# A change to a kernel

A Trainium2 kernel in Tile. Each change is traced through the code before it is run; then its result is given, and at the end why.

## The inputs

From the reference program:

~~~python
D_MODEL = 1024
BATCH = 1
SEQ = 128
DEPTH = 1
DEC_BATCH = 1
DEC_SEQ = 1024
PAST_LEN = 128
GRID_W = 64
S5_WIDTH = 512
S5_GROUP = 16
S5_GROUPS = S5_WIDTH // S5_GROUP
S5_STATE = 64
FFT_WIDTH = D_MODEL - S5_WIDTH
FFT_GROUPS = 4
FFT_GROUP = FFT_WIDTH // FFT_GROUPS
N_BRANCH = 2
IN_WIDTH = S5_WIDTH + FFT_WIDTH + N_BRANCH * D_MODEL
_FF_RAW = -(-8 * D_MODEL // 3)
D_FF = -(-_FF_RAW // 256) * 256
N_MOD = 6
EPS = 1e-6
kernel_name = "hybrid_s5_fnet_flow_step"
_drawn_inputs = setup_inputs
def setup_inputs(seed: int = 0) -> dict:
    key = jax.random.key(seed)
    ks = iter(jax.random.split(key, 40))
    f32 = jnp.float32
    D, G, P, H = D_MODEL, S5_GROUPS, S5_STATE, S5_GROUP
    def nrm(shape, scale):
        return jax.random.normal(next(ks), shape, f32) * scale
    lam_im_base = jnp.pi * jnp.arange(P, dtype=f32)
    return {
        "x_prompt": nrm((BATCH, SEQ, D), 1.0),
        "x_sample": nrm((DEC_BATCH, DEC_SEQ, D), 1.0),
        "state_s5": nrm((DEC_BATCH, DEPTH, 2, 2, G, P), 0.5),
        "c": nrm((DEC_BATCH, D), 1.0),
        "c_ctx": nrm((D,), 1.0),
        "norm1_g": 1.0 + nrm((DEPTH, D), 0.02),
        "norm2_g": 1.0 + nrm((DEPTH, D), 0.02),
        "w_ada": nrm((DEPTH, D, N_MOD * D), 0.5 * D ** -0.5),
        "b_ada": nrm((DEPTH, N_MOD * D), 0.01),
        "w_in": nrm((DEPTH, D, IN_WIDTH), D ** -0.5),
        "s5_lambda_re": -0.5 + nrm((DEPTH, 2, G, P), 0.01),
        "s5_lambda_im": lam_im_base + nrm((DEPTH, 2, G, P), 0.01),
        "s5_log_step": jax.random.uniform(next(ks), (DEPTH, 2, G), f32,
                                          math.log(1e-3), math.log(1e-1)),
        "s5_b_re": nrm((DEPTH, 2, G, P, H), (2 * H) ** -0.5),
        "s5_b_im": nrm((DEPTH, 2, G, P, H), (2 * H) ** -0.5),
        "s5_c_re": nrm((DEPTH, 2, G, H, P), P ** -0.5),
        "s5_c_im": nrm((DEPTH, 2, G, H, P), P ** -0.5),
        "s5_d": nrm((DEPTH, S5_WIDTH), 1.0),
        "w_glu": nrm((DEPTH, S5_WIDTH, S5_WIDTH), S5_WIDTH ** -0.5),
        "b_glu": nrm((DEPTH, S5_WIDTH), 0.01),
        "w_proj_s5": nrm((DEPTH, S5_WIDTH, D), S5_WIDTH ** -0.5),
        "w_proj_fft": nrm((DEPTH, FFT_WIDTH, D), FFT_WIDTH ** -0.5),
        "w_out": nrm((DEPTH, D, D), D ** -0.5),
        "w_ffn_gate": nrm((DEPTH, D, D_FF), D ** -0.5),
        "w_ffn_up": nrm((DEPTH, D, D_FF), D ** -0.5),
        "w_ffn_down": nrm((DEPTH, D_FF, D), D_FF ** -0.5),
        "final_norm_g": 1.0 + nrm((D,), 0.02),
    }
def setup_inputs(seed=0):
    import zlib
    import numpy as np
    out = dict(_drawn_inputs(seed))
    spreads = {}
    factors = {'norm1_g': 8.499,
     'norm2_g': 8.0,
     'b_ada': 3.057,
     's5_lambda_re': 20.035,
     's5_c_re': 3.328,
     's5_c_im': 3.293,
     'w_glu': 2.888,
     'b_glu': 64.0,
     'final_norm_g': 7.606}
    for name, (base, spread) in spreads.items():
        noise = np.random.default_rng([zlib.crc32(name.encode()), seed]).standard_normal(out[name].shape)
        drawn = base * np.exp(spread * noise) if base else spread * noise
        out[name] = __import__('jax').numpy.asarray(drawn.astype(out[name].dtype))
    for name, factor in factors.items():
        out[name] = (out[name] * factor).astype(out[name].dtype)
    return out
~~~

## The kernel

This version passes the check below. Parts that the changes do not touch are left out, as marked.

~~~python
import math
from contextlib import ExitStack
import numpy as np
import concourse.bass as bass
import concourse.tile as tile
from concourse import mybir
from concourse._compat import with_exitstack
F32 = mybir.dt.float32
F32R = mybir.dt.float32r
I32 = mybir.dt.int32
AF = mybir.ActivationFunctionType
ALU = mybir.AluOpType
PSUM = bass.MemoryType.PSUM
DRAM = bass.MemoryType.DRAM
D = 1024
NS = 1024
NP = 128
TOK = NS + NP
CH = 384
NCH = TOK // CH
NSV = "SSSVVVSSS"
KT = D // 128
FF = 2816
NF = FF // 128
G, P, H = 32, 64, 16
T = 8
CP, CS = NP // T, NS // T
CC = CP + CS
GQ = 4
GU = 8
NB = G // GQ
# ... lines 32 to 35 left out
NSG = 4
NW = 3
# ... lines 38 to 40 left out
NWH = 6
# ... lines 42 to 55 left out
def tile_flow_step(ctx: ExitStack, tc: tile.TileContext, a, o):
    nc = tc.nc
    V, S, PL, PE, SY = nc.vector, nc.scalar, nc.gpsimd, nc.tensor, nc.sync
    def open_pool(name, bufs=1, side="left", space=None):
        kw = {} if space is None else {"space": space}
        if space is DRAM:
            return tc.alloc_tile_pool(name=name, bufs=bufs, **kw)
        return tc.alloc_tile_pool(name=name, bufs=bufs, side=side, reuse_waits="tile", **kw)
    dram = open_pool("dram", space=DRAM)
    cst = open_pool("cst")
    wr = open_pool("wr")
# ... lines 67 to 71 left out
    def load(pool, name, src, shape, tag=None, dt=F32, eng=None, bufs=None):
        t = pool.tile(shape, dt, tag=tag or name, name=name, bufs=bufs)
        (eng or SY).dma_start(out=t, in_=src)
        return t
    def f32(ap):
        return ap.bitcast(F32)
    def half(src, name, eng=None, pool=None, bufs=4):
        w = (pool or wr).tile([128, 2, 512], F32R, tag="wh", bufs=bufs, name="wh_" + name)
        S.copy(out=w[:, 0], in_=src)
        (eng or PL).tensor_tensor(w[:, 1], src, f32(w[:, 0]), ALU.subtract)
        return w
    def weight(src, name, eng=None, pool=None):
        st = wr.tile([128, 1024], F32, tag="ws", bufs=2, name="ws_" + name)
        SY.dma_start(out=st, in_=src)
# ... lines 86 to 107 left out
    S.activation(out=cs[:, :, 0:2], in_=cT, func=AF.Silu)
# ... lines 109 to 112 left out
        S.activation(out=t, in_=v, func=AF.Sqrt)
        V.reciprocal(out=r, in_=t)
# ... lines 115 to 123 left out
                box["ps"] = aux_tile(f"ada{b}")
# ... lines 125 to 139 left out
    def ada_vec(pool, mod, kk, get, gain=None):
        def done(bb, mp):
# ... lines 142 to 151 left out
            else:
                V.scalar_tensor_tensor(res, pm3, 1.0,
                                       gain[:, 4 * bb:4 * bb + 4].unsqueeze(2).to_broadcast([128, 4, 2]),
                                       ALU.add, ALU.mult)
        return [st for bb in range(2)
                for st in ada_steps(pool, 2 * mod + bb, kk, get, lambda mp, bb=bb: done(bb, mp))]
    def ada_rows(pool, mod, kk, get, put):
        selb = load(pool, "selb", a["selb"], [128, 256])
        def done(b, mp):
            for g in range(2):
                ps = aux_tile(f"gps{mod}_{b}{g}")
                PE.matmul(ps, selb[:, 128 * g:128 * g + 128], mp, start=True, stop=True)
                put(g, 512 * b, ps)
        return [st for bb in range(2)
                for st in ada_steps(pool, 2 * mod + bb, kk, get, lambda mp, bb=bb: done(bb, mp))]
    def wa_ring(pool, kk, bufs):
        return lambda name: pool.tile([128, kk, 512], F32, tag="wa", bufs=bufs, name=name)
    ab0 = open_pool("ab0")
    pwa = open_pool("pwa")
    pSt = open_pool("pSt")
# ... lines 172 to 183 left out
    def norm_tr(t, ii=range(3)):
        if ii[0] == 0:
            xnT.append(pa.tile([128, KT, CH], F32, tag="xnT", bufs=3, name=f"xnT{t}"))
        for i in ii:
            tt = 3 * t + i
            for hh in range(2):
                ps = mm_tile(f"tr{tt}_{hh}")
# ... lines 191 to 195 left out
                if hh:
                    S.copy(out=dst, in_=src)
                else:
                    V.tensor_copy(dst, src)
    hs = [ab0.tile([128, 2, KT, CH], F32R, tag=f"h{t}", name=f"h{t}") for t in range(2)]
    def h_split(t, k, eng):
        src, hi, lo = xnT[t][:, k, :], hs[t][:, 0, k, 0:CH], hs[t][:, 1, k, 0:CH]
        S.copy(out=hi, in_=src)
        last[t] = eng.tensor_tensor(lo, src, f32(hi), ALU.subtract).ins
# ... lines 205 to 208 left out
    def h_chunk(t, ks=range(KT)):
        if t == 2 and ks[0] == 0:
            hs.append(abc.tile([128, 2, KT, CH + 2], F32R, tag="h2", name="h2"))
            S.copy(out=hs[2][:, 0, :, CH:CH + 2], in_=mods[0])
            V.tensor_tensor(hs[2][:, 1, :, CH:CH + 2], mods[0], f32(hs[2][:, 0, :, CH:CH + 2]), ALU.subtract)
        runs = [(0, CH, 0)] if t < 2 else [(0, 256, 0), (256, CH, 1)]
        for k in ks:
            for (c0, c1, g) in runs:
                V.tensor_scalar(xnT[t][:, k, c0:c1], xnT[t][:, k, c0:c1], mods[1][:, k, g:g + 1], None, ALU.mult)
# ... lines 218 to 220 left out
    g1T = cst.tile([128, KT], F32, tag="g1T", name="g1T")
# ... lines 222 to 227 left out
    def mmh(ps, w, t, k, first, last):
        w, wsl = w[k // 4], slice(128 * (k % 4), 128 * (k % 4) + 128)
        ps, hi, lo = ps[:, 0:CH + 2 * (t == 2)], hs[t][:, 0, k, :], hs[t][:, 1, k, :]
# ... lines 231 to 233 left out
    def proj_half(w, t, name, hf, ps=None):
        ps = ps or mm_tile(name)
        for k in range(4 * hf, 4 * hf + 4):
            mmh(ps, w, t, k, k == 0, k == KT - 1)
        return ps
    pwu = open_pool("pwu", side="right")
    pw = open_pool("pw", side="right")
    uss = {}
    for q in (1, 0, 3, 2):
        uss[q] = pw.tile([128, T, CC], F32, tag=f"us{q}", name=f"us{q}")
    def evac_u(q, t, ps):
        us = uss[q]
        if t < 2:
            S.copy(out=us[:, ::-1, CP + 48 * t:CP + 48 * t + 48], in_=ps[:, 0:CH].rearrange("p (c s) -> p s c", s=T))
# ... lines 248 to 250 left out
        S.activation(out=us[:, ::-1, CP + 96:CC], in_=ps[:, 0:256].rearrange("p (c s) -> p s c", s=T),
                     func=AF.Identity, bias=ub[:, 0:1])
        S.activation(out=us[:, ::-1, 0:CP], in_=ps[:, 256:CH].rearrange("p (c s) -> p s c", s=T),
                     func=AF.Identity, bias=ub[:, 1:2])
        V.tensor_scalar(us[:, :, CP:CP + 96], us[:, :, CP:CP + 96], ub[:, 0:1], None, ALU.add)
# ... lines 256 to 258 left out
        SY.dma_start(out=sel2, in_=a["sel2"])
        SY.dma_start(out=g1T, in_=a["g1T"])
# ... lines 261 to 264 left out
    def load_s5():
        for n_, z in (("log_step", "lst"), ("lam_re", "lre"), ("lam_im", "lim")):
            sp[z] = load(pSt, z, a[n_], [128, G])
    def proj_unit(w, t, name):
        ps = mm_tile(name)
        for k in range(KT):
            mmh(ps, w, t, k, k == 0, k == KT - 1)
        return ps
    def u_unit(q, t):
        evac_u(q, t, proj_unit(wu[q], t, f"u{q}_{t}"))
# ... lines 275 to 307 left out
    def st(name, shape, bufs=None):
        return pS.tile(shape, F32, tag=name, name=name, bufs=bufs)
    def tt_(name, shape=(128, G), bufs=None):
# ... lines 311 to 315 left out
    def vexp(x, out, nm):
        n_, r_, p_, e_ = tt_(nm + "n"), tt_(nm + "r"), tt_(nm + "p"), tt_(nm + "e")
        i_ = pSt.tile([128, G], I32, tag=nm + "i", name=nm + "i")
        PL.tensor_scalar(n_, x, 1.4426950408889634, 12582912.0, ALU.mult, ALU.add)
        PL.tensor_scalar(n_, n_, 12582912.0, None, ALU.subtract)
# ... lines 321 to 336 left out
    PL.tensor_scalar(n_, n_, 12582912.0, None, ALU.subtract)
# ... lines 338 to 361 left out
    Ak = tt_("Ak", (128, 2, 9, G))
    Fk = tt_("Fk", (128, 2, T, G))
    t1 = tt_("t1", (128, 2, 8, G))
    t2 = tt_("t2", (128, 2, 8, G))
    fin, h0 = st("fin", [128, 2, G]), st("h0", [128, 2, G])
    s1_, s2_ = fin.unsqueeze(2), h0.unsqueeze(2)
# ... lines 368 to 371 left out
    def cmul(out, x, br, bi, n, t1=t1, t2=t2):
        sh = [128, 2, n, G]
        PL.tensor_tensor(t1[:, :, 0:n], x, br.unsqueeze(1).unsqueeze(1).to_broadcast(sh), ALU.mult)
        PL.tensor_tensor(t2[:, :, 0:n], x, bi.unsqueeze(1).unsqueeze(1).to_broadcast(sh), ALU.mult)
        PL.tensor_tensor(out[:, 0], t1[:, 0, 0:n], t2[:, 1, 0:n], ALU.subtract)
# ... lines 377 to 379 left out
    fr2 = st("f", [128, 2, G])
# ... lines 381 to 383 left out
    V.reciprocal(out=den, in_=q1)
# ... lines 385 to 387 left out
    PL.tensor_scalar(nr, Ak[:, 0, 1, :], 1.0, None, ALU.subtract)
# ... lines 389 to 392 left out
    PL.tensor_tensor(fr2[:, 0], q1, den, ALU.mult)
    PL.tensor_tensor(q1, ni, lre, ALU.mult)
    PL.tensor_tensor(q2, nr, lim, ALU.mult)
    PL.tensor_tensor(q1, q1, q2, ALU.subtract)
    PL.tensor_tensor(fr2[:, 1], q1, den, ALU.mult)
    fA = st("fA", [128, 2, NB, T, GQ])
    cmul(Fk, Ak[:, :, 0:8], fr2[:, 0], fr2[:, 1], T)
    Aw = st("Aw", [128, 2, T, G])
    NL = 7
    Sg = st("Sg", [128, 3, NL, G])
# ... lines 403 to 407 left out
    g2T = load(cst, "g2T", a["g2T"], [128, KT])
    SY.dma_start(out=h0, in_=a["h0"])
    dq = load(pS, "dq", a["dq"], [128, 8])
    eyeq = load(pS, "eyeq", a["eyeq"], [128, H])
    def in_unit(j0, nm, piece, out, func):
        for f in range(2):
            w = weight(a["w_in"][j0 + f], f"{nm}{f}", eng=V)
            sh = psh.tile([128, 2], F32, tag="sh", bufs=2, name=f"sh{f}_{nm}")
            for t in (2, 0, 1):
                ps, dst = proj_unit(w, t, f"{nm}{f}_{t}"), piece(f, t)
                if t == 2:
                    S.copy(out=sh, in_=ps[:, CH:CH + 2])
# ... lines 420 to 424 left out
    Ud, Kd, Yd = [], [], []
# ... lines 426 to 432 left out
    with tc.issue_after(last[1]):
        V.tensor_copy(Aw[0:64], Ak[0:64, :, 1:9])
        V.tensor_copy(Aw[64:128], Ak[64:128, :, 8:0:-1])
        for ri in range(2):
            for rows, ts in ((slice(0, 64), slice(None)), (slice(64, 128), slice(None, None, -1))):
                V.tensor_copy(fA[rows, ri], Fk[rows, ri, ts].rearrange("p t (q g) -> p q t g", g=GQ))
    pSt.release()
    pwa.release()
    abc = open_pool("abc")
    psh = open_pool("psh")
    ft = psh.tile([128, 6, 128], F32, tag="ft", name="ft")
    fad = dram.tile([NB * T, 3, GQ, 128], F32, tag="fad", name="fad")
# ... lines 445 to 447 left out
    S.copy(out=ft[:, 0:2], in_=ps_[:, 0:256])
    S.activation(out=ft[:, 2:4], in_=ps_[:, 256:512], func=AF.Copy, scale=-1.0)
    S.copy(out=ft[:, 4:6], in_=ps_[:, 256:512])
    for b in range(2):
        for z in range(3):
            SY.dma_start(out=fad[32 * b:32 * b + 32, z], in_=ft[:, 2 * z + b])
    h_chunk(2)
    u_unit(3, 1)
    u_unit(2, 2)
    u_unit(3, 2)
    u_unit(0, 2)
    u_unit(1, 2)
    for q in range(4):
        ud = dram.tile([T, H, GU * CC], F32, tag=f"ud{q}", name=f"ud{q}")
        SY.dma_start(out=ud.rearrange("s h (g c) -> (h g) s c", g=GU), in_=uss[q])
        Ud.append(ud)
        Yd.append(dram.tile([T, H, GU * CC], F32, tag=f"yd{q}", name=f"yd{q}"))
    for q in range(NB):
        Kd.append(dram.tile([H, GQ, 240], F32, tag=f"kd{q}", name=f"kd{q}"))
# ... lines 467 to 480 stand in the diff
                                          ap=[[n3, T], [0, H], [1, n3]]))
        Bt = q5.tile([128, 2, GQ * 128], F32, tag="Bt", bufs=2, name=f"Bt{q}")
# ... lines 483 to 495 stand in the diff
        def bp(par, ri):
            return par[:, ri].unsqueeze(2).to_broadcast(sh)
        def v4(t, ri):
# ... lines 499 to 524 stand in the diff
            for v, cs_ in ((2, slice(0, 112)), (0, slice(112, 128)), (1, slice(128, 240))):
                for ri in range(2):
                    for g4 in range(4):
# ... lines 528 to 534 stand in the diff
                                        ps[:, 112:128], ALU.mult, ALU.add).ins
        kd = Kd[q]
        for g4 in range(4):
            SY.dma_start(out=kd[:, g4::4, :], in_=KX[32 * g4:32 * g4 + 16])
        Tm = q5.tile([128, GQ, 128], F32, tag="T", bufs=2, name=f"T{q}")
        win = bass.AP(tensor=kd.tensor, offset=kd.offset,
                      ap=[[16, T], [GQ * 240, H], [240, GQ], [1, 128]])
        SY.dma_start(out=Tm, in_=win)
        with tc.issue_after(i_):
            V.tensor_tensor(Gt, FA_[:, 0:1].to_broadcast([128, 2, GQ * 128]), Bt, ALU.mult)
# ... lines 545 to 555 stand in the diff
            for g0 in range(0, GQ, 2):
                ng = 2
                ps = aux_tile(f"v{q}_{ri}{g0}")
                for g in range(ng):
                    PE.matmul(ps[:, CC * g:CC * g + CC], Win[:, ri, 128 * (g0 + g):128 * (g0 + g) + 128],
                              U[:, g0 + g, :], start=True, stop=True)
                v = ps[:, 0:CC * ng].rearrange("p (g c) -> p g c", g=ng)
                xg = X[:, ri, g0:g0 + ng]
                S.copy(out=xg[0:64, :, 1:CC + 1], in_=v[0:64])
                S.copy(out=xg[64:128, :, CP + 1:CC + 1], in_=v[64:128, :, CC - 1:CP - 1:-1])
                S.copy(out=xg[64:128, :, 1:CP + 1], in_=v[64:128, :, CP - 1::-1])
        def step(lv, dst, src):
            m = dst.shape[3]
            shp = [128, 2, GQ, m]
            A, B = (q5.tile([128, 2, GQ, CC // 2], F32, tag=f"{z}{q % 2}", name=f"{z}{q}_{lv}_{m}")[:, :, :, 0:m] for z in ("ta", "tb"))
            V.tensor_tensor(A, src, Sc[:, 0, lv, gs].unsqueeze(1).unsqueeze(3).to_broadcast(shp), ALU.mult)
            V.tensor_tensor(B, src, Sg[:, :, lv, gs].unsqueeze(3).to_broadcast(shp), ALU.mult)
            V.tensor_tensor(dst, dst, A, ALU.add)
            V.tensor_tensor(dst, dst, B[:, ::-1], ALU.add)
        for lv in range(4):
            d = 1 << lv
            step(lv, X[:, :, :, 2 * d:CC + 1:2 * d], X[:, :, :, d:CC + 1 - d:2 * d])
        V.tensor_copy(fin[:, :, gs], X[:, :, :, CP])
        V.tensor_copy(X[:, :, :, CP], h0[:, :, gs])
        for lv in range(4, 7):
            d = 16 << (lv - 4)
            step(lv, X[:, :, :, CP + d:CC:16], X[:, :, :, CP:CC - d:16])
        for lv in (3, 2, 1, 0):
            d = 1 << lv
            step(lv, X[:, :, :, 3 * d:CC + 1:2 * d], X[:, :, :, 2 * d:CC + 1 - d:2 * d])
        return U, X
    def s5_out(q, W, Tm, U, X):
        Xo = q5.tile([128, 2, GQ, CC], F32, tag="Xo", name=f"Xo{q}")
        S.copy(out=Xo[0:64], in_=X[0:64, :, :, 0:CC])
        S.copy(out=Xo[64:128, :, :, 0:CP], in_=X[64:128, :, :, CP - 1::-1])
        S.copy(out=Xo[64:128, :, :, CP:CC], in_=X[64:128, :, :, CC - 1:CP - 1:-1])
        ys = q5.tile([128, GQ, CC], F32, tag="gty", name=f"ys{q}")
        for g0 in range(0, GQ, 2):
            ng = 2
            ps = aux_tile(f"y{q}_{g0}")
            for g in range(ng):
                gg = g0 + g
                pg = ps[:, CC * g:CC * g + CC]
                PE.matmul(pg, Tm[:, gg, :], U[:, gg, :], start=True, stop=False)
                PE.matmul(pg, W[:, 0, 128 * gg:128 * gg + 128], Xo[:, 0, gg, :], start=False, stop=False)
                PE.matmul(pg, W[:, 1, 128 * gg:128 * gg + 128], Xo[:, 1, gg, :], start=False, stop=True)
            S.copy(out=ys[:, g0:g0 + ng, :], in_=ps[:, 0:CC * ng].rearrange("p (g c) -> p g c", g=ng))
        u0 = GQ * q % GU
        SY.dma_start(out=Yd[GQ * q // GU].rearrange("s h (g c) -> (s h) g c", g=GU)[:, u0:u0 + GQ, :], in_=ys)
    SG = []
    UF = []
    def gate(p):
        fu, j0 = (AF.Sigmoid, 8 + 2 * p) if p < 8 else (AF.Identity, 2 * p - 12)
        dst = [dram.tile([128, TOK], F32, tag=f"ind{j0 + f}", name=f"ind{j0 + f}") for f in range(2)]
        (SG if p < 8 else UF).extend(dst)
        def piece(f, t):
            return q5.tile([128, CH], F32, tag="sg", bufs=NSG, name=f"in{j0 + f}_{t}")
        in_unit(j0, f"g{p}", piece, lambda f, t, t_: S.dma_start(out=dst[f][:, CH * t:CH * t + CH], in_=t_), fu)
# ... lines 614 to 624 stand in the diff
            gate(ORD[q])
        if q == NB - 1:
            for p in ORD[NB:]:
                gate(p)
        s5_out(q, pre[q][0], pre[q][2], *run_[q])
        if q < NB - 2:
# ... lines 631 to 636 stand in the diff
        return pf.tile([128, TOK], F32, tag="uf", bufs=NUF, name=f"uf{g}")
    Fq = load(pf, "Fq", a["fF"], [128, 128])
    uft = [uf_tile(g) for g in range(2)]
    for g in range(2):
        SY.dma_start(out=uft[g], in_=UF[g])
    Ct = [load(pf, f"Ct{i}", a["fC"][i], [128, 258]) for i in range(4)]
    St = [load(pf, f"St{i}", a["fS"][i], [128, 257]) for i in range(4)]
    c512 = load(pf, "c512", a["f512"], [1, 258])
    C1 = load(pf, "C1", a["fC1"], [128, 128])
    S1 = load(pf, "S1", a["fS1"], [128, 128])
    VPc = pf.tile([128, 5, 256], F32, tag="VPc", name="VPc")
    VPs = pf.tile([128, 5, 256], F32, tag="VPs", name="VPs")
    VPn = pf.tile([128, 5, 4], F32, tag="VPn", name="VPn")
    V5c = pf.tile([1, 260], F32, tag="V5c", name="V5c")
    V.memset(VPs, 0.0)
    u512 = pf.tile([128, 4], F32, tag="u512", name="u512")
    def fft_rows(g):
        uf = uft[g]
        ue = pf.tile([128, 512], F32, tag="ue", bufs=2, name=f"ue{g}")
        uo = pf.tile([128, 512], F32, tag="uo", bufs=2, name=f"uo{g}")
        V.tensor_tensor(ue[:, 1:512], uf[:, 1:512], uf[:, 1023:512:-1], ALU.add)
        V.tensor_tensor(uo[:, 1:512], uf[:, 1:512], uf[:, 1023:512:-1], ALU.subtract)
# ... lines 659 to 662 left out
        for lt in range(4):
            rows = slice(256 * (lt % 2) + lt // 2, 256 * (lt % 2) + 256, 2)
            PE.matmul(pv[:, 65 * lt:65 * lt + 65], ue[:, rows], Fq[:, 0:65], start=True, stop=True)
            PE.matmul(pv[:, 260 + 63 * lt:323 + 63 * lt], uo[:, rows], Fq[:, 65:128], start=True, stop=True)
# ... lines 667 to 670 left out
        S.copy(out=VPc[:, 0:4, 64 * g:64 * g + 64], in_=pe4[:, :, 0:64])
        V.tensor_copy(VPn[:, 0:4, g:g + 1], pe4[:, :, 64:65])
        V.tensor_copy(VPs[:, 0:4, 64 * g + 1:64 * g + 64], po4)
        S.copy(out=VPc[:, 4, 64 * g:64 * g + 64], in_=pp[:, 0:64])
        V.tensor_copy(VPn[:, 4, g:g + 1], pp[:, 64:65])
        V.tensor_copy(VPs[:, 4, 64 * g + 1:64 * g + 64], pp[:, 65:128])
        S.copy(out=V5c[:, 64 * g:64 * g + 64], in_=pp[0:1, 128:192])
# ... lines 678 to 684 left out
    psh.release()
    abc.release()
    ab0.release()
    pz = open_pool("pz")
# ... lines 689 to 703 left out
    S.copy(out=nod, in_=nb[0:4, 0:256])
    S.copy(out=ny[:, 256:257], in_=na[0:4, 256:257])
    V.tensor_tensor(ny[:, 0:256], na[0:4, 0:256], nod, ALU.add)
    V.tensor_tensor(ny[:, 512:256:-1], na[0:4, 0:256], nod, ALU.subtract)
    S.copy(out=ny[:, 516:644], in_=nb[0:4, 256:384])
    for p in range(2):
        cs_ = slice(128 * p, 128 * p + 128)
        ev, od, oo, pp = mm_tile(f"ev{p}"), mm_tile(f"od{p}"), mm_tile(f"oo{p}"), aux_tile(f"fp{p}")
        for h in range(2):
            PE.matmul(od[:, 0:256], VPc[:, 2 + h, cs_], Ct[2 + h][:, 0:256], start=(h == 0), stop=(h == 1))
        for h in range(2):
            PE.matmul(oo[:, 0:255], VPs[:, h, cs_], St[h][:, 1:256], start=(h == 0), stop=(h == 1))
        for h in range(2):
            PE.matmul(oo[:, 255:511], VPs[:, 2 + h, cs_], St[2 + h][:, 1:257], start=(h == 0), stop=(h == 1))
        for h in range(2):
            PE.matmul(ev[:, 0:257], VPc[:, h, cs_], Ct[h][:, 0:257], start=(h == 0), stop=False)
        PE.matmul(ev[:, 0:257], V5c[:, cs_], c512[:, 0:257], start=False, stop=True)
        PE.matmul(pp[:, 0:128], VPc[:, 4, cs_], C1, start=True, stop=True)
        PE.matmul(pp[:, 128:256], VPs[:, 4, cs_], S1, start=True, stop=True)
        osb = pf.tile([128, 640], F32, tag="osb", bufs=1, name=f"osb{p}")
        S.copy(out=osb[:, 0:256], in_=od[:, 0:256])
        S.copy(out=osb[:, 256:511], in_=oo[:, 0:255])
        S.copy(out=osb[:, 512:640], in_=pp[:, 128:256])
        V.tensor_tensor(slo[:, 1:256], oo[:, 255:510], osb[:, 256:511], ALU.add)
        V.tensor_tensor(shi[:, 1:256], oo[:, 255:510], osb[:, 256:511], ALU.subtract)
        V.tensor_copy(slo[:, 256:257], oo[:, 510:511])
        V.tensor_tensor(alo[:, 0:256], ev[:, 0:256], osb[:, 0:256], ALU.add)
        V.tensor_tensor(ahi, ev[:, 0:256], osb[:, 0:256], ALU.subtract)
        V.tensor_copy(alo[:, 256:257], ev[:, 256:257])
        dp = pf.tile([128, 2, 644], F32, tag="dp", bufs=2, name=f"dp{p}")
        for v, op in ((0, ALU.subtract), (1, ALU.add)):
# ... lines 735 to 737 left out
        def emit_yf(kt, v):
# ... lines 739 to 741 left out
            for dst, src in segs:
                S.copy(out=dst[:, 0], in_=src)
                PL.tensor_tensor(dst[:, 1], src, f32(dst[:, 0]), ALU.subtract)
# ... lines 745 to 751 left out
        def tile(self, shape, dt, tag, bufs, name):
            t_ = pf.tile([128, 512], F32, tag={"adab": "uo", "modp": "ue"}[tag], bufs=2, name=name)
            return t_[0:1] if tag == "adab" else t_
# ... lines 755 to 760 left out
    pg = open_pool("pg", side="right")
# ... lines 762 to 764 left out
    for q in range(4):
        zt = pg.tile([128, T, CC], F32, tag="zt", bufs=2, name=f"zt{q}")
        SY.dma_start(out=zt, in_=Yd[q].rearrange("s h (g c) -> (h g) s c", g=GU))
        S.activation(out=z32[:, q, 0:NS].rearrange("p (c s) -> p s c", s=T), in_=zt[:, :, CP:CC],
                     func=AF.Gelu_apprx_tanh)
        S.activation(out=z32[:, q, NS:TOK].rearrange("p (c s) -> p s c", s=T), in_=zt[:, :, 0:CP],
                     func=AF.Gelu_apprx_tanh)
        for t in range(NCH):
            zs = z32[:, q, CH * t:CH * t + CH]
            S.copy(out=zc[t][:, 0, q], in_=zs)
            V.tensor_tensor(zc[t][:, 1, q], zs, f32(zc[t][:, 0, q]), ALU.subtract)
    wgl = [weight(a["w_glu"][jj], f"glu{jj}") for jj in range(2)]
    for t in range(NCH):
        z2.append(pz.tile([128, 2, 4, CH], F32R, tag="z", bufs=4, name=f"z2_{t}"))
        for j in range(4):
            ps = mm_tile(f"glu{j}_{t}")
            for k in range(4):
                c0 = 512 * (j % 2) + 128 * k
                mm3(ps[:, 0:CH], wgl[j // 2], c0, zc[t], (slice(None), k, slice(None)),
                    k == 0, k == 3)
            sgz = pg.tile([128, CH], F32, tag="sgz", bufs=2, name=f"sgz{j}_{t}")
            S.activation(out=sgz, in_=ps[:, 0:CH], func=AF.Sigmoid, bias=bglu[:, j:j + 1])
            V.tensor_tensor(sgz, sgz, z32[:, j, CH * t:CH * t + CH], ALU.mult)
            S.copy(out=z2[t][:, 0, j], in_=sgz)
            V.tensor_tensor(z2[t][:, 1, j], sgz, f32(z2[t][:, 0, j]), ALU.subtract)
    pg.release()
    pf.release()
    pgb = open_pool("pgb", side="right")
    gb2_ = pgb.tile([128, 2, D], F32, tag="gb", name="gb2")
    gb2 = [gb2_[:, 0], gb2_[:, 1]]
    pm0 = open_pool("pm0", side="right")
    pM = open_pool("pM", side="right")
    mc = [[pm0.tile([128, KT, CH], F32R, tag=f"m0{v}", name=f"m0{v}") for v in "ab"]]
    for t in range(1, NCH):
        m_ = pM.tile([128, 2, KT, CH], F32R, tag=f"m{t}", name=f"m{t}")
        mc.append([m_[:, 0], m_[:, 1]])
    get_wa = wa_ring(pM, 2, 2)
    pm_ = open_pool("pm", side="right")
# ... lines 803 to 808 left out
    g5d = dram.tile([2, D], F32, tag="g5d", name="g5d")
    def put2(g, c0, ps):
        S.copy(out=gb2[g][:, c0:c0 + 512], in_=ps)
    bg += ada_rows(pm_, 2, 2, get_wa, put2)
    def proj_pair(j):
        nonlocal nsl
        w = weight(a["w_pj"][j], f"pj{j}")
        for t in range(NCH):
            cs_ = slice(CH * t, CH * t + CH)
            sl = []
            for v in range(2):
                sl.append(sgc[:, nsl % 8, :])
                nsl += 1
                SY.dma_start(out=sl[v], in_=SG[8 * v + j][:, cs_])
            p1_, p2_ = mm_tile(f"p1_{j}_{t}"), mm_tile(f"p2_{j}_{t}")
            for k in range(4):
                mm3(p1_[:, 0:CH], w, 128 * k, z2[t], (slice(None), k, slice(None)),
                    k == 0, k == 3)
            for k in range(4):
                mm3(p2_[:, 0:CH], w, 512 + 128 * k, yf, (slice(None), k, cs_),
# ... lines 829 to 833 left out
            if j == KT - 1 and t == NCH - 1:
                V.tensor_copy(hi, sl[0])
            else:
                S.copy(out=hi, in_=sl[0])
            V.tensor_tensor(lo, sl[0], f32(hi), ALU.subtract)
            for _ in range(1 + (nsl % 12 != 0) * XBG):
                if bg:
                    bg.pop(0)()
    for j in range(KT):
        proj_pair(j)
    run(bg)
    pm_.release()
    pz.release()
    wr.release()
    wr = open_pool("wrB")
    pTA = open_pool("pTA")
    TA = pTA.tile([128, 5 * TW], F32R, tag="TA", name="TA")
    psp.release()
    psp = pst_ = open_pool("psB", space=PSUM)
    TAv = TA.rearrange("p (t v b k c) -> p t v b k c", t=5, v=2, b=7, k=4)
    x1d = dram.tile([9, 128, D], F32, tag="x1d", name="x1d")
    pss, xns = {}, {}
    pss_ = open_pool("pss")
    HK = (0, 0, 1, 1, 2, 1, 1, 0)
    def weight_ws(src, name, n=1024):
        st = wr.tile([128, n], F32, tag="ws", bufs=NWS, name="ws_" + name)
        SY.dma_start(out=st, in_=src)
        return st
    def split(src, name, eng=None, pool=None):
        w = (pool or wr).tile([128, 2, src.shape[-1]], F32R, tag="wh", bufs=6 if pool else NWH, name="wh_" + name)
# ... lines 864 to 876 stand in the diff
                    p = pss[t][i][n]
                    PE.matmul(p, mc[t][0][:, k, ts_], w[n][:, 0], start=(k == 0), stop=False)
                    PE.matmul(p, mc[t][0][:, k, ts_], w[n][:, 1], start=False, stop=False)
                    PE.matmul(p, mc[t][1][:, k, ts_], w[n][:, 0], start=False, stop=(k == KT - 1))
            for _ in range(HK[k]):
                if hooks:
                    hooks.pop(0)()
    scr = {}
    def scratch(pool, t):
        if t == 0:
            scr[0] = [pool.tile([128, KT * CH], F32, tag=f"m0{v}", name=f"scr0{v}") for v in "ab"]
        else:
            s_ = pool.tile([128, 2 * KT * CH], F32, tag=f"m{t}", name=f"scr{t}")
            scr[t] = [s_[:, 0:KT * CH], s_[:, KT * CH:]]
    def slot(t, i, n=1):
        return scr[t][i // 3][:, 1024 * (i % 3):1024 * (i % 3 + n)]
    HBS = (0, 0, 0, 0, 1, 0, 2, 0, 3)
    XS = (2, 0, 2, 2, 1, 0, 2, 0, 2)
    def out_norm(t):
        A, X = {}, {}
# ... lines 897 to 899 left out
        def load_x(i):
            tt = 3 * t + i
            X[i] = slot(XS[tt], 3) if XS[tt] < 2 else wr.tile([128, D], F32, tag="fsA", name=f"xr{tt}")
            SY.dma_start(out=X[i], in_=a["x"][128 * tt:128 * tt + 128, :])
        def evac(i):
            tt = 3 * t + i
            for n in range(2):
                ns = slice(512 * n, 512 * n + 512)
# ... lines 908 to 911 left out
        for i in range(3):
            tt = 3 * t + i
            x, xn = X[i], A[i]
            for n in range(2):
                ns = slice(512 * n, 512 * n + 512)
# ... lines 917 to 925 left out
    def h2_hooks(t):
        hbs = {}
        def half(i, hh):
# ... lines 929 to 952 left out
            if hh == 1:
                V.tensor_tensor(hb[:, 4], hb[:, 0], hb[:, 1], ALU.subtract)
                V.tensor_tensor(hb[:, 6], hb[:, 2], hb[:, 0], ALU.subtract)
                V.tensor_tensor(hb[:, 5], hb[:, 2], hb[:, 4], ALU.subtract)
                V.tensor_tensor(hb[:, 7], hb[:, 5], hb[:, 3], ALU.subtract)
                if tt == 5:
                    late.append(lambda: store(hb, tt))
                else:
                    store(hb, tt)
        def store(hb, tt):
            tv = TAv[:, tt] if tt < 5 else subs["B"][0][:, tt - 5]
            S.copy(out=tv[:, 0], in_=hb[:, 1:8])
            for eng, b0, b1 in ((V, 0, 4), (PL, 4, 7)) if tt < 6 else ((V, 0, 5), (PL, 5, 7)):
                eng.tensor_tensor(tv[:, 1, b0:b1], hb[:, b0 + 1:b1 + 1], f32(tv[:, 0, b0:b1]), ALU.subtract)
# ... lines 967 to 975 left out
    pM.release()
    pT = open_pool("pT", side="right")
# ... lines 978 to 982 left out
    psp.release()
    B11, B22, B21, T1, T2, T3, T4 = range(7)
    ffd = dram.tile([NF, 128, TOK], F32, tag="ffd", name="ffd")
# ... lines 986 to 988 left out
    def open_sub(s, pools, tpool, tag=None):
# ... lines 990 to 993 left out
        if tag:
            t_ = tpool.tile([128, KT * CH], F32, tag=tag, name="fst" + s)
# ... lines 996 to 1002 left out
    LO, HI = slice(0, 512), slice(512, 1024)
# ... lines 1004 to 1010 left out
    def ffn_unit(p, kind, which, hooks=()):
        hooks = list(hooks)
        gate_ = kind == "g"
        src = a["w_g"] if gate_ else a["w_u"]
# ... lines 1015 to 1025 left out
        s1 = wr.tile([128, 512], F32, tag="S1", name="s1_" + nm)
# ... lines 1027 to 1031 left out
        def product(w, tb, z):
            for s in which:
                tv, nt, _ = subs[s]
# ... lines 1035 to 1037 left out
                for k in range(4):
                    ks = slice(128 * k, 128 * k + 128)
# ... lines 1040 to 1043 left out
            if hooks:
                with ExitStack() as es:
                    for i_ in ev.values() if p else ():
                        es.enter_context(tc.issue_after(i_))
                    hooks.pop(0)()
        def ve(*x):
            ev["V"] = V.tensor_tensor(*x).ins
        def sc(**x):
            ev["S"] = S.copy(**x).ins
# ... lines 1053 to 1066 left out
        h = split(a11, nm + "a11", le(0))
        PL.tensor_tensor(s1, a21, a22, ALU.add)
        PL.tensor_tensor(a21, a21, a11, ALU.subtract)
        PL.tensor_tensor(a11, s1, a11, ALU.subtract)
        product(h, B11, "Z")
        each(lambda s, b, t, fs: sc(out=t[:, 0], in_=b["Z"]))
        h = split(a11, nm + "s2", le(1))
        product(h, T2, "W")
        each(lambda s, b, t, fs: ve(t[:, 0], t[:, 0], b["W"], ALU.add))
        h = split(a21, nm + "s3", le(2))
        product(h, T3, "X")
        each(lambda s, b, t, fs: ve(t[:, 1], t[:, 0], b["X"], ALU.subtract))
        h = split(s1, nm + "s1", le(3))
# ... lines 1080 to 1082 left out
        h = split(a12, nm + "a12", le(4))
        PL.tensor_tensor(a12, a12, a11, ALU.subtract)
        product(h, B21, "Z")
        put(0, 1, "Z")
        h = split(a22, nm + "a22", le(5))
        product(h, T4, "X")
        each(lambda s, b, t, fs: ve(t[:, 2], t[:, 0], b["X"], ALU.subtract))
        put(1, 1, 2)
        h = split(a12, nm + "s4", le(6))
# ... lines 1092 to 1094 left out
        if not gate_:
            for s in which:
                _, nt, c0 = subs[s]
                st_ = dict(out=ffd[2 * p:2 * p + 2, :, c0:c0 + 128 * nt].rearrange("f p c -> p f c"),
                           in_=fsl[s].rearrange("p f t e c -> p f (t e c)"))
                if p == NF // 2 - 1:
                    last_st.append(st_)
# ... lines 1102 to 1105 left out
    ps1 = open_pool("psF1", space=PSUM)
    pst_ = open_pool("psT", space=PSUM, side="right")
    open_sub("A", {z: ps1 for z in "ZWXY"}, wr)
    def ada5():
        pa_ = [pst_.tile([128, 512], F32, tag="ad", bufs=2, name=f"ad{b}") for b in range(2)]
        box = {}
        def slot_(name):
            return wr.tile([128, 2, 512], F32, tag="wh", bufs=NWH, name=name)
# ... lines 1114 to 1126 left out
        def rows():
            mp, rw = slot_("mp5"), slot_("row5")
            for b in range(2):
                S.copy(out=mp[:, b], in_=pa_[b])
                ps = pst_.tile([128, 512], F32, tag="ad", bufs=2, name=f"ad5r{b}")
                PE.matmul(ps[0:2], sel2, mp[:, b], start=True, stop=True)
                S.copy(out=rw[0:2, b], in_=ps[0:2])
            SY.dma_start(out=g5d.rearrange("g (b c) -> g b c", b=2), in_=rw[0:2])
        return [bias] + [lambda b=b, hh=hh: step(b, hh) for b in range(2) for hh in range(4)] + [rows]
    hk, no = h2_hooks(2), (lambda: None)
    a5 = ada5()
    def take(n, h=None):
        st_ = [a5.pop(0) for _ in range(n)]
# ... lines 1140 to 1147 left out
    pst_.release()
    ps2 = open_pool("psF2", space=PSUM)
    open_sub("B", {z: ps2 for z in "ZWXY"}, pm0, "m0a")
    ad = {m: dram.tile([7, 128, 2, 512], F32, tag=f"ad{m}", name=f"ad{m}") for m in range(STD[0])}
    stg = pm0.tile([128, 3, 2, 512], F32R, tag="m0b", name="stg")
    nstg = 0
    def a_steps(m):
        a_ = {f"{f}{z}": ra[m][:, f, h] for f in range(2) for z, h in (("L", LO), ("H", HI))}
        def comb(out, x, y, op=ALU.subtract):
            V.tensor_tensor(a_[out], a_[x], a_[y], op)
        def p6():
            comb("0H", "0H", "1H", ALU.add)
            comb("0L", "0H", "0L")
        def one(ki):
            nonlocal nstg
            src = a_[dict(P1="0L", P2="1L", P6="0L", P7="0L", P4="1H", P5="0H", P3="1L")[KEYS[ki]]]
            st_ = stg[:, nstg % 3]
            nstg += 1
            S.copy(out=st_[:, 0], in_=src)
            V.tensor_tensor(st_[:, 1], src, f32(st_[:, 0]), ALU.subtract)
# ... lines 1168 to 1171 left out
        p7a, p7b = (lambda: comb("1L", "1L", "0L")), (lambda: comb("0L", "1H", "0L"))
# ... lines 1173 to 1184 left out
    ps2.release()
    ps1.release()
    pss_.release()
    pTA.release()
# ... lines 1189 to 1196 left out
    AT, BT, PT, raws, araw, wraw = {}, {}, {}, {}, {}, {}
    pR = pE = pW = None
    def ringed(kind, shape, dt, tag, n, tag2, n2, name):
# ... lines 1200 to 1203 left out
        return wr.tile(shape, dt, tag=tag, bufs=n, name=name)
# ... lines 1205 to 1210 left out
    def split2(w, src, eng=None):
        S.copy(out=w[:, 0], in_=src)
# ... lines 1213 to 1255 left out
        SY.dma_start(out=pr, in_=ffd[2 * m:2 * m + 2][:, :, NS:TOK].rearrange("f p c -> p f c"))
# ... lines 1257 to 1270 left out
            B = wr.tile([128, 2, 512], F32R, tag="wh" if ki < 6 else "ftA", bufs=NWH if ki < 6 else 1, name=f"B0{key}")
# ... lines 1272 to 1274 left out
        BT[m, key] = split2(B, bsrc, V)
# ... lines 1276 to 1281 left out
        BT[m, (k, n)] = split2(b_new(f"B{m}{k}{n}"), bsrc, V)
    def bank(z, name):
        return psp.tile([128, 2, 512], F32, tag=z, name=name)
    def prods(ps, terms, first, last=True):
# ... lines 1286 to 1290 left out
    def prod(ps, ms, key, r, first):
        for p in range(2):
            c0 = 256 * r + 128 * p
            prods(ps[:, p], [(AT[m, key][:, :, c0:c0 + 128], BT[m, key]) for m in ms], first)
    def prodp(ps, ms, key, f, first, stop=True):
# ... lines 1296 to 1299 left out
    def add_to(dst, ps, first=False):
# ... lines 1301 to 1304 left out
    def block(bi, step):
# ... lines 1306 to 1309 left out
        U = [bank("Z", f"U0{bi}"), bank("W", f"U1{bi}")]
# ... lines 1311 to 1350 left out
        Z = bank("Z", f"Zp{bi}")
# ... lines 1352 to 1385 left out
        S.activation(out=sq, in_=ACC[:, tt, HI if h else LO], func=AF.Square, accum_out=ss9[:, tt, h:h + 1])
# ... lines 1387 to 1402 left out
    def quad1(ps, i, j, r, p):
        c0 = 256 * r + 128 * p
# ... lines 1405 to 1534 left out
def _layout(i):
# ... lines 1536 to 1558 left out
    rows = []
# ... lines 1560 to 1574 left out
    for n in "bc":
        ri = []
# ... lines 1577 to 1600 left out
~~~

## The check

Each version is built for the chip and then run in the instruction-level simulator with its race detector on. The run must end, and the outputs must be finite and agree with the reference within bounds. A version can fail by a data race, a semaphore race, a deadlock, NaN or inf, wrong values, a read of memory that it has not written, or a refusal by the build. The simulator fills memory that was never written with NaN and refuses most reads of bytes that still belong to an earlier tile. Tile gives a tile its slot at its first write; tiles of one tag take their slots in the order in which the code first writes them, while other ready work may be reordered; a deadlock over slots is found when the kernel is built.

## Change 1, to the kernel above

~~~diff
--- before.py
+++ after.py
@@ -467,14 +467,27 @@
     pw.release()
     pwu.release()
     pa.release()
+    pbb = open_pool("pbb", side="right")
     q5 = open_pool("q5", side="right")
+    BP = pbb.tile([128, 2, G, H], F32, tag="BP", name="BP")
+    SY.dma_start(out=BP, in_=a["b_p"])
+    CP_ = pbb.tile([128, 2, G, H], F32, tag="CP", name="CP")
+    SY.dma_start(out=CP_, in_=a["c_p"])
+    BB = pbb.tile([128, 2, G * H + H], F32, tag="BB", name="BB")
+    BT = q5.tile([128, 2, G * H], F32, tag="W", bufs=NW, name="BT").rearrange("p r (g h) -> p r g h", g=G)
+    BZ = [pbb.tile([128, 2, 2, GQ * H + H], F32, tag=f"BZ{i}", name=f"BZ{i}") for i in range(2)]
+    for z in BZ:
+        PL.memset(z, 0.0)
+    b4 = BB[:, :, 0:G * H].rearrange("p r (g h) -> p r g h", g=G)
+    PL.memset(BB[:, :, G * H:], 0.0)
+    PL.tensor_scalar(CP_[:, 1], CP_[:, 1], -1.0, None, ALU.mult)
+    for ri in range(2):
+        fb = [fr2[:, r].unsqueeze(2).to_broadcast([128, G, H]) for r in range(2)]
+        PL.tensor_tensor(b4[:, ri], BP[:, ri], fb[0], ALU.mult)
+        PL.tensor_tensor(BT[:, ri], BP[:, 1 - ri], fb[1], ALU.mult)
+        PL.tensor_tensor(b4[:, ri], b4[:, ri], BT[:, ri], ALU.subtract if ri == 0 else ALU.add)
     tabs = {}
     def s5_load(q):
-        gs = slice(GQ * q, GQ * q + GQ)
-        Bp = q5.tile([128, 2, GQ, H], F32, tag="Bp", bufs=2, name=f"Bp{q}")
-        SY.dma_start(out=Bp, in_=a["b_p"][:, :, gs, :])
-        Cp = q5.tile([128, 2, GQ, H], F32, tag="Cp", bufs=2, name=f"Cp{q}")
-        SY.dma_start(out=Cp, in_=a["c_p"][:, :, gs, :])
         FA_ = q5.tile([128, 3, GQ * 128], F32, tag="FA", bufs=2, name=f"FA{q}")
         n3, n2 = 3 * GQ * 128, 2 * GQ * 128
         SY.dma_start(out=FA_, in_=bass.AP(tensor=fad.tensor, offset=fad.offset + T * n3 * q,
@@ -483,13 +496,13 @@
         b_t = a["b_t"]
         SY.dma_start(out=Bt, in_=bass.AP(tensor=b_t.tensor, offset=b_t.offset + n2 * q,
                                          ap=[[0, T], [NB * n2, H], [1, n2]]))
-        tabs[q] = (Bp, Cp, FA_, Bt)
+        tabs[q] = (FA_, Bt)
     def s5_prep(q):
         gs = slice(GQ * q, GQ * q + GQ)
         if q + 1 < NB:
             s5_load(q + 1)
-        Bp, Cp, FA_, Bt = tabs.pop(q)
-        V.tensor_scalar(Cp[:, 1], Cp[:, 1], -1.0, None, ALU.mult)
+        FA_, Bt = tabs.pop(q)
+        Cp = CP_[:, :, gs]
         sh = [128, GQ, T, H]
         def bt(tab, ri):
             return tab[:, ri, :, gs].rearrange("p t g -> p g t").unsqueeze(3).to_broadcast(sh)
@@ -499,26 +512,15 @@
             return t[:, ri].rearrange("p (g t h) -> p g t h", g=GQ, t=T)
         W = q5.tile([128, 2, GQ * 128], F32, tag="W", bufs=NW, name=f"W{q}")
         Gt = q5.tile([128, 2, GQ * 128], F32, tag="G", bufs=NG, name=f"G{q}")
-        Wt = q5.tile([128, 2, GQ * 128], F32, tag="Wt", name=f"Wt{q}")
         for ri in range(2):
             V.tensor_tensor(v4(W, ri), bt(Aw, 0), bp(Cp, ri), ALU.mult)
-            V.tensor_tensor(v4(Wt, ri), bt(Aw, 1), bp(Cp, 1 - ri), ALU.mult)
-            V.tensor_tensor(W[:, ri], W[:, ri], Wt[:, ri], ALU.subtract if ri else ALU.add)
-        return gs, Bp, Cp, W, Gt, FA_, Bt
-    def s5_prep2(q, gs, Bp, Cp, W, Gt, FA_, Bt):
-        bb = q5.tile([128, 3, 2, GQ * H + H], F32, tag="bb", name=f"bb{q}")
-        b4 = bb[:, :, :, 0:GQ * H].rearrange("p v r (g h) -> p v r g h", g=GQ)
-        bt1 = q5.tile([128, 240], F32, tag="KX", name=f"bt1{q}")[:, 0:2 * GQ * H].rearrange("p (r g h) -> p r g h", r=2, g=GQ)
-        shb = [128, GQ, H]
-        V.memset(bb, 0.0)
-        for ri in range(2):
-            fb = [fr2[:, r, gs].unsqueeze(2).to_broadcast(shb) for r in range(2)]
-            V.tensor_tensor(b4[:, 0, ri], Bp[:, ri], fb[0], ALU.mult)
-            V.tensor_tensor(bt1[:, ri], Bp[:, 1 - ri], fb[1], ALU.mult)
-            V.tensor_tensor(b4[:, 0, ri], b4[:, 0, ri], bt1[:, ri],
-                            ALU.subtract if ri == 0 else ALU.add)
-        V.tensor_copy(bb[0:64, 1], bb[0:64, 0])
-        V.tensor_copy(bb[64:128, 2], bb[64:128, 0])
+            V.tensor_tensor(v4(Gt, ri), bt(Aw, 1), bp(Cp, 1 - ri), ALU.mult)
+            V.tensor_tensor(W[:, ri], W[:, ri], Gt[:, ri], ALU.subtract if ri else ALU.add)
+        return gs, Cp, W, Gt, FA_, Bt
+    def s5_prep2(q, gs, Cp, W, Gt, FA_, Bt):
+        bz, c0 = BZ[q % 2], H * GQ * q
+        for v, rows in ((0, slice(0, 64)), (1, slice(64, 128))):
+            PL.tensor_copy(bz[rows, v], BB[rows, :, c0:c0 + GQ * H + H])
         KX = q5.tile([128, GQ // 4, 240], F32, tag="KX", name=f"KX{q}")
         for aa in range(GQ // 4):
             ps = aux_tile(f"kx{q}_{aa}")
@@ -528,7 +530,8 @@
                         g = 4 * aa + g4
                         src = (Cp[:, ri, g], W[:, ri, 128 * g:128 * g + 112],
                                W[:, ri, 128 * g + 16:128 * g + 128])[v]
-                        PE.matmul(ps[32 * g4:32 * g4 + 32, cs_], bb[:, v, ri, H * g:H * g + 32], src,
+                        b_ = bz[:, v - 1, ri, H * g:H * g + 32] if v else BB[:, ri, c0 + H * g:c0 + H * g + 32]
+                        PE.matmul(ps[32 * g4:32 * g4 + 32, cs_], b_, src,
                                   start=(ri == 0), stop=(ri == 1), skip_group_check=True)
             S.copy(out=KX[:, aa], in_=ps[:, 0:240])
             i_ = V.scalar_tensor_tensor(KX[:, aa, 112:128], eyeq, dq[:, GQ // 4 * q + aa:GQ // 4 * q + aa + 1],
@@ -545,11 +548,16 @@
             V.tensor_tensor(FA_[:, 1:3], FA_[:, 1:3], Bt[:, ::-1], ALU.mult)
             V.tensor_tensor(Gt, Gt, FA_[:, 1:3], ALU.add)
         return W, Gt, Tm
+    Us = {}
+    def u_load(q):
+        if q >= NB:
+            return
+        Us[q] = q5.tile([128, GQ, CC], F32, tag="U", bufs=3, name=f"U{q}")
+        u0 = GQ * q % GU
+        SY.dma_start(out=Us[q], in_=Ud[GQ * q // GU].rearrange("s h (g c) -> (s h) g c", g=GU)[:, u0:u0 + GQ, :])
     def s5_run(q, Win):
         gs = slice(GQ * q, GQ * q + GQ)
-        U = q5.tile([128, GQ, CC], F32, tag="U", bufs=2, name=f"U{q}")
-        u0 = GQ * q % GU
-        SY.dma_start(out=U, in_=Ud[GQ * q // GU].rearrange("s h (g c) -> (s h) g c", g=GU)[:, u0:u0 + GQ, :])
+        U = Us.pop(q)
         X = q5.tile([128, 2, GQ, CC + 1], F32, tag="X", bufs=2, name=f"X{q}")
         V.memset(X[:, :, :, 0:1], 0.0)
         for ri in range(2):
@@ -614,11 +622,14 @@
     def prep(q):
         return s5_prep2(q, *s5_prep(q))
     s5_load(0)
+    u_load(0)
+    u_load(1)
     pre, run_ = [prep(0)], []
     gate(ORD[0])
     pre.append(prep(1))
     run_.append(s5_run(0, pre[0][1]))
     for q in range(NB):
+        u_load(q + 2)
         if q < NB - 1:
             run_.append(s5_run(q + 1, pre[q + 1][1]))
         if q:
@@ -631,6 +642,7 @@
             pre.append(prep(q + 2))
     SY.dma_start(out=o["fin"], in_=fin)
     q5.release()
+    pbb.release()
     pS.release()
     pf = open_pool("pf", side="right")
     def uf_tile(g):
@@ -864,13 +876,23 @@
         S.copy(out=w[:, 0, :], in_=src)
         (eng or PL).tensor_tensor(w[:, 1, :], src, f32(w[:, 0, :]), ALU.subtract)
         return w
+    wlo = dram.tile([KT, 2, 128, 512], F32, tag="wlo", name="wlo")
     def out_mm(t, hooks=()):
         hooks = list(hooks)
         pss[t] = [[psp.tile([128, 512], F32, tag="mm", bufs=8, name=f"o{t}_{i}{n}") for n in range(2)]
                   for i in range(3)]
         for k in range(KT):
             raw = weight_ws(a["w_out"][k], f"out{t}_{k}")
-            w = [split(raw[:, 512 * n:512 * n + 512], f"out{t}_{k}{n}", PL if n and t < 2 else V) for n in range(2)]
+            w = []
+            for n in range(2):
+                rn = raw[:, 512 * n:512 * n + 512]
+                if t == 0:
+                    w.append(split(rn, f"out{t}_{k}{n}", PL if n else V))
+                    SY.dma_start(out=wlo[k, n], in_=f32(w[n][:, 1]))
+                else:
+                    w.append(wr.tile([128, 2, 512], F32R, tag="wh", bufs=NWH, name=f"wh_out{t}_{k}{n}"))
+                    SY.dma_start(out=f32(w[n][:, 1]), in_=wlo[k, n])
+                    S.copy(out=w[n][:, 0], in_=rn)
             for i in range(3):
                 ts_ = slice(128 * i, 128 * i + 128)
                 for n in range(2):
~~~

### Trace

1. Hunks in order.
- Pool `pbb` (right side) is opened under `q5`. It holds `BP`, `CP_`, `BB` and two `BZ` tiles. `BT` takes a slot of tag `"W"`.
- `s5_load` loses `Bp` and `Cp`.
- `s5_prep` slices `CP_` and uses `Gt` as its temporary instead of `Wt`.
- `s5_prep2` copies windows of `BB` into `BZ[q % 2]`, and the matmul stationary operand becomes `b_`.
- `u_load` hoists the `U` DMA, and tag `"U"` grows to 3 slots.
- `pbb.release()` is added.
- DRAM tile `wlo` keeps the low halves of `w_out` from t=0, and t=1 and t=2 reload them.

2. Pool order. Right side: `pw`, `pwu`, then `pa` are released, and `pbb` then `q5` are opened. Release goes `q5`, `pbb`, `pS`. That is last-in first-out, given that `pS` was already directly beneath `q5`.

3. Shapes of the preamble. The old code sliced `a["b_p"][:, :, gs, :]` into `[128,2,GQ,H]`, so the whole array is `[128,2,32,16]` and fits `BP`. `CP_` is the same. `BB` is `[128,2,528]`. `b4` covers columns 0..511 and `PL.memset(BB[:, :, G * H:], 0.0)` covers 512..527, so all 528 are written. `BT` is `[128,2,512]`, viewed as `[128,2,32,16]`, and `BT[:, ri]` is written before it is read in each trip. The arithmetic for ri=0 is BP0·f0 − BP1·f1, and for ri=1 it is BP1·f0 + BP0·f1, as before.

4. Is the sign of `CP_[:, 1]` applied once? The old line ran on each freshly loaded `Cp`. The new one runs once on the whole array and the loop's negation is removed. Every group is negated exactly once, and both the `bp` reads and `src` come after it.

5. Slots of tag `"W"`, with NW = 3. First writes come in the order BT, W0, W1, W2, so W2 takes the slot of BT. The last reader of BT is the ri=1 add on GpSimd, which depends on nothing from W2. W3 takes W0's slot in `prep(3)`, after `s5_out(0)` in trip 0. W4 takes W1's slot after `s5_out(1)`. No cycle forms.

6. Does `Gt` as a temporary damage anything? `v4(Gt, ri)` is written and then read by the combine into `W[:, ri]`. Later `V.tensor_tensor(Gt, FA_[:, 0:1]..., Bt, ALU.mult)` overwrites all 2×512 elements. Its first write is now earlier, in `s5_prep`. NG is on a line left out, but `prep(1)` already wrote G1 before `s5_run(0, ...)` read G0 in code order, so NG is likely at least 2. In trip q, `prep(q + 2)` comes after `s5_run(q + 1)`, so G(q) was read before in code order. The move stays behind the same readers.

7. `BZ` indexing. The old plane 1 held rows 0:64 and plane 2 held rows 64:128. The new copies put `(0, slice(0, 64))` and `(1, slice(64, 128))`, read as `bz[:, v - 1]`: v=1 gives plane 0 and v=2 gives plane 1. They agree. The other halves stay zero, because the memset precedes them and copies touch only their own rows.

8. Window bounds. q=0: c0=0, copy 0:80. q=3: c0=192, copy 192:272. q=7: c0=448, copy 448:528, exactly the end of `BB`. In `b_` with g=3 the columns are 48:80 of 80, and for v=0 and q=7 they are 496:528. Columns 64:80 used to be zero and, for q < 7, now hold the next quad's first group. They land in PSUM rows 32·g4+16 to 32·g4+32 for g4=3, rows 112..127. `SY.dma_start(out=kd[:, g4::4, :], in_=KX[32 * g4:32 * g4 + 16])` takes rows 96..111 only, so the difference is finite and discarded.

9. Reuse of `BZ[0]` at q=2: the GpSimd copy overwrites what q=0's matmuls read. These are accesses to one tile, and the framework orders a write after the tracked reads. On GpSimd itself, the Trainium skill's GPSIMD page warns that cores are not held back between Pool instructions when another core's partitions are read. Every new Pool operation here keeps input and output on the same partitions, so each core reads only its own. All operands are in SBUF, so no PSUM rule is touched.

10. `U` ring with 3 slots. Before the loop U0 and U1 load. Trip 0 loads U2 and runs U1. Trip 1 loads U3 into the slot of U0, whose last reader is `s5_out(0)` in trip 0. Trip 5 loads U7 over U4, last read in trip 4. Trips 6 and 7 call `u_load(8)` and `u_load(9)`, which return. `Us.pop(q)` finds keys 0..7, each filled first. Could the DMA block the SY queue for ever? Its wait is on matmuls whose own SY loads were issued before it, so the answer is no. `Ud` was written by earlier tracked DMAs.

11. Space in bytes per partition. `pbb`: 4096+4096+4224+2560 = 14976. U adds 4·144·4 = 2304. Removed: Bp and Cp 2048, Wt 4096, bb 1920, together 8064. Net growth is 9216. Known tags in `q5` with NG=2: FA 12288, Bt 8192, W 12288, G 8192, KX 960, T 4096, U 6912, X 9280, ta and tb 9216, Xo 4608, gty 2304, sg 6144, summing to 84480. With `pbb` that is 99456. Adding h0 and h1 49152, h2 24704, `psh` about 3088 and `wr` 24576 gives 200976.

12. The visible `pS` tiles (Aw 2048, fA 2048, Sg 2688, fin, h0 and f 768, dq and eyeq 96) add 7648, which gives 208624 against about 208 KiB = 212992. `cst`, `Sc` and NG are not printed, so the total cannot be completed. It is narrow, yet the visible part leaves about 4.3 KB, and the visible `cst` vectors are 32 bytes each. This is the main residual risk of H.

13. `wlo` shapes and order. `wlo[k, n]` is `[128,512]`, matching `w[n][:, 1]`. In t=0 all 16 pieces are stored, and t=1 and t=2 read the same indices. The DMA page of the Trainium skill says a DMA reading another's bytes needs the completion wait; `wlo` is a pool tile, so the framework records write then read and places that wait.

14. Dtypes. A float32r destination would count as a cast, allowed only on GpSimd. Both sides here are F32 through `f32(...)`, so SY is legal. The bits loaded are those already rounded by the split, so low halves are unchanged. Might the builder object to a float32r matmul operand filled by an F32 DMA? The Trainium skill does not say. In the passing code `stg` is F32R beside an F32 DRAM tile `ad`, which suggests the same round trip, but its reload lines are left out.

15. `wh` ring, NWH=6, two per k. In t=1 the low DMA for k=3 waits for the matmuls of k=0, whose raw and low loads stand earlier on SY. At t=0 the store holds its slot until it completes, and for its data it waits only for the split. `S.copy(out=w[n][:, 0], in_=rn)` writes the other half, so both halves are written before the matmuls.

16. Names. `BT` is rebound later by `AT, BT, PT, ... = {}, ...` before its new use, and `CP_` does not shadow `CP`. Nothing printed breaks.

17. Weighing. No fault follows from the printed lines. The riskiest new access is the reload of `wlo` into float32r slots, closed by `SY.dma_start(out=wlo[k, n], in_=f32(w[n][:, 1]))` with tracked ordering. What remains is a build refusal from space or an operand check. The forecast is that the version passes.

Verdict before the run: it passes the check (chance of passing: 79 in 100).

### Result

The version passed the check. It also gave the right result on a Trainium2 chip.

## Why change 1 passed

A near version failed with a data race:

~~~text
PsumBankConflict: PSUM bank conflict (core 0): PE WRITE(kx0_0_1243) and the earlier PE WRITE(kx0_0_1243) both use PSUM bank 0, partitions 0-31, and nothing orders them: the earlier instruction is PE instruction #478 and engine PE is only synchronized with PE instructions through #416. PSUM collision: two Tensor Engine matmuls from different row tiles (stationary operands at SBUF partitions 64 and 0, tiling mode 64x32) write the same PSUM bank quadrant (partitions 0-31 and 0-31) without ordering. The PE array runs different row tiles of one tiling mode concurrently; on trn2 this is NRT error 1004 (PSUM_COLLISION) at 4 or more fp32 columns per matmul and silently wrong sums at 1-2 columns.
[cut]
~~~

From that version to this one (the hunks that bear on the fault; 2 others are left out):

~~~diff
--- before.py
+++ after.py
@@ -474,5 +475,8 @@
     SY.dma_start(out=CP_, in_=a["c_p"])
     BB = pbb.tile([128, 2, G * H + H], F32, tag="BB", name="BB")
-    BT = pbb.tile([128, 2, G, H], F32, tag="BT", name="BT")
+    BT = q5.tile([128, 2, G * H], F32, tag="W", bufs=NW, name="BT").rearrange("p r (g h) -> p r g h", g=G)
+    BZ = [pbb.tile([128, 2, 2, GQ * H + H], F32, tag=f"BZ{i}", name=f"BZ{i}") for i in range(2)]
+    for z in BZ:
+        PL.memset(z, 0.0)
     b4 = BB[:, :, 0:G * H].rearrange("p r (g h) -> p r g h", g=G)
     PL.memset(BB[:, :, G * H:], 0.0)
@@ -516,16 +519,18 @@
         return gs, Cp, W, Gt, FA_, Bt
     def s5_prep2(q, gs, Cp, W, Gt, FA_, Bt):
+        bz, c0 = BZ[q % 2], H * GQ * q
+        for v, rows in ((0, slice(0, 64)), (1, slice(64, 128))):
+            PL.tensor_copy(bz[rows, v], BB[rows, :, c0:c0 + GQ * H + H])
         KX = q5.tile([128, GQ // 4, 240], F32, tag="KX", name=f"KX{q}")
         for aa in range(GQ // 4):
             ps = aux_tile(f"kx{q}_{aa}")
-            for v, rows, cs_ in ((2, slice(64, 128), slice(0, 112)), (0, slice(0, 128), slice(112, 128)),
-                                 (1, slice(0, 64), slice(128, 240))):
+            for v, cs_ in ((2, slice(0, 112)), (0, slice(112, 128)), (1, slice(128, 240))):
                 for ri in range(2):
                     for g4 in range(4):
                         g = 4 * aa + g4
-                        src = (Cp[:, ri, g], W[0:64, ri, 128 * g + 16:128 * g + 128],
-                               W[64:128, ri, 128 * g:128 * g + 112])[v]
-                        c0 = H * (GQ * q + g)
-                        PE.matmul(ps[32 * g4:32 * g4 + 32, cs_], BB[rows, ri, c0:c0 + 32], src,
+                        src = (Cp[:, ri, g], W[:, ri, 128 * g:128 * g + 112],
+                               W[:, ri, 128 * g + 16:128 * g + 128])[v]
+                        b_ = bz[:, v - 1, ri, H * g:H * g + 32] if v else BB[:, ri, c0 + H * g:c0 + H * g + 32]
+                        PE.matmul(ps[32 * g4:32 * g4 + 32, cs_], b_, src,
                                   start=(ri == 0), stop=(ri == 1), skip_group_check=True)
             S.copy(out=KX[:, aa], in_=ps[:, 0:240])
~~~

The easiest place to break was the operand shape of the three KX products. All write one `ps` bank, and each `g4` writes the same quadrant for v=2, 0 and 1.

The near version dropped the zero padding and sliced real rows: `BB[rows, ri, c0:c0 + 32]`, with `slice(64, 128)` for v=2 and `slice(0, 64)` for v=1. That makes 64-row tiles at SBUF partitions 64 and 0. The message reports exactly those starts, mode 64x32, on partitions 0-31 of bank 0. Likely the pair is a v=2 and a v=1 matmul with g4=0; the message does not name `v`. Their columns (0:112 and 128:240) are disjoint, which does not help. The rule, stated by the message and by the Trainium skill's PSUM page, is that different row tiles of one tiling mode must not write one bank quadrant unordered.

This version reads `W[:, ri, ...]` over 128 partitions against `bz[:, v - 1, ri, ...]`, so every product spans all rows and no second row tile exists. The sums stay right because `PL.memset(z, 0.0)` zeroes both planes once and `PL.tensor_copy(bz[rows, v], BB[rows, ...])` fills only rows 0:64 of plane 0 and rows 64:128 of plane 1. In the kernel before the change, `V.memset(bb, 0.0)` and the two half-row copies gave the same protection.

The trace in hindsight. The forecast was right. Step 7 came nearest to deciding it: it matched the zero halves of `BZ` to the old planes. It treated them only as a matter of values and never asked about row tiles, so the main risk was left unclosed.

Step 9 is false in "so each core reads only its own": Pool cores count from the operand's start. Core 4 wrote rows 64..79 of `BB`; the copy starting at 64 reads them with core 0. The framework's tracked ordering has to cover this.

The byte sums in steps 11 and 12 recount correctly. The build settles their space doubt and step 14's doubt about the float32r reload. Step 12 (`cst`, `Sc`, NG) and step 14 (`stg` reload) rested on left-out lines.

To carry over. When a change reslices or drops zero padding on matmul operands that share a PSUM bank, check which SBUF partitions each stationary operand starts at and spans: different row tiles of one tiling mode writing one bank quadrant unordered collide even at disjoint columns.
